# A change to a kernel

A Trainium2 kernel in Tile. Each change is traced through the code before it is run; then its result is given, and at the end why.

## The inputs

From the reference program:

~~~python
D_MODEL = 1024
BATCH = 1
SEQ = 512
DEPTH = 1
CHUNK = 64
Q_BLOCK = 128
ROPE_THETA = 500000.0
EPS = 1e-6
NEG = -1e30
MLA_HEADS = 8
MLA_Q_LORA = 384
MLA_KV_LORA = 256
MLA_NOPE = 64
MLA_ROPE = 32
MLA_V = 64
DSA_HEADS = 8
DSA_HEAD_DIM = 64
DSA_ROT = DSA_HEAD_DIM // 4
IDX_HEADS = 8
IDX_DIM = 64
IDX_ROT = IDX_DIM // 4
DSA_TOPK_MAX = 256
N_GROUPS = 8
EXPERTS_PER_GROUP = 4
N_EXPERTS = N_GROUPS * EXPERTS_PER_GROUP
EXPERT_FF = 256
TOPK_IN_GROUP = 2
IN_SIZES = (
    MLA_Q_LORA,
    MLA_KV_LORA,
    MLA_ROPE,
    DSA_HEADS * DSA_HEAD_DIM,
    DSA_HEADS * DSA_HEAD_DIM,
    DSA_HEADS * DSA_HEAD_DIM,
    IDX_HEADS * IDX_DIM,
    IDX_DIM,
    IDX_HEADS,
    D_MODEL,
    D_MODEL,
)
IN_WIDTH = sum(IN_SIZES)
N_META = 16
CONV_WIDTH = D_MODEL
CONV_KERNEL = 31
RWKV_HEAD = 64
RWKV_HEADS = D_MODEL // RWKV_HEAD
RWKV_WIDTH = RWKV_HEADS * RWKV_HEAD
DECAY_LORA = 64
ICLR_LORA = 64
GATE_LORA = 160
D_FF = 2816
FFN_KERNEL = 3
ALPHA = (2.0 * DEPTH) ** 0.25
def setup_inputs(seed=0):
    out = dict(first_inputs(seed))
    for name, value in second_inputs(seed + 1).items():
        if name != "x":
            out[name + "_2"] = value
    return out
def setup_inputs(seed=0):
    import zlib
    import numpy as np
    out = dict(_drawn_inputs(seed))
    spreads = {}
    factors = {'mla_q_norm_g': 2.944, 'b_router_group': 2.857, 'b_router_expert': 3.609}
    for name, (base, spread) in spreads.items():
        noise = np.random.default_rng([zlib.crc32(name.encode()), seed]).standard_normal(out[name].shape)
        drawn = base * np.exp(spread * noise) if base else spread * noise
        out[name] = __import__('jax').numpy.asarray(drawn.astype(out[name].dtype))
    for name, factor in factors.items():
        out[name] = (out[name] * factor).astype(out[name].dtype)
    return out
~~~

## The kernel

This version passes the check below. Parts that the changes do not touch are left out, as marked.

~~~python
import math
from contextlib import ExitStack
import numpy as np
import concourse.bass as bass
import concourse.tile as tile
from concourse import mybir
from concourse.bass import ds
from concourse._compat import with_exitstack
F32 = mybir.dt.float32
F32R = mybir.dt.float32r
I32 = mybir.dt.int32
AF = mybir.ActivationFunctionType
OP = mybir.AluOpType
PSUM = bass.MemoryType.PSUM
# ... lines 15 to 21 left out
def _constants():
# ... lines 23 to 64 left out
    c["id32"] = np.tile(np.eye(32, dtype=np.float32), (4, 1))
# ... lines 66 to 79 left out
def tile_blocks(ctx: ExitStack, tc: tile.TileContext, a, out, dbg=None):
    nc = tc.nc
    V, A, G, TE, SY = nc.vector, nc.scalar, nc.gpsimd, nc.tensor, nc.sync
# ... lines 83 to 134 left out
        V.tensor_tensor(l, r, h, op=OP.subtract)
# ... lines 136 to 143 left out
    def wtile1(src, kt, n):
        hs, ls = [], []
        step = 1024 // n
        for k0 in range(0, kt, step):
# ... lines 148 to 153 left out
            hs += [h[:, k * n:(k + 1) * n] for k in range(m)]
            ls += [l[:, k * n:(k + 1) * n] for k in range(m)]
        return hs, ls
    def load_w(w, c0, n, kt=8):
        return wtile1(lambda a_, b_, dst: SY.dma_start(dst, kview(w)[:, a_:b_, c0:c0 + n]), kt, n)
    def mm3(o, lh, ll, rh, rl, start, stop):
        TE.matmul(o, lh, rh, start=start, stop=False)
        TE.matmul(o, lh, rl, start=False, stop=False)
        TE.matmul(o, ll, rh, start=False, stop=stop)
# ... lines 163 to 167 left out
        V.tensor_scalar(s, x, mul, eps, op0=OP.mult, op1=OP.add)
# ... lines 169 to 177 left out
        A.activation(y, x, AF.Sqrt, scale=mul, bias=epst[eps][:p])
        V.reciprocal(y, y)
        return y
    def vectors(name, parts):
        n = sum(sum(k for _, k in rows) for rows in parts)
# ... lines 183 to 185 left out
        for rows in parts:
            w = sum(k for _, k in rows)
            r = U("T", "vecr", n=128)
            if any(src.shape[0] % 128 for src, _ in rows):
# ... lines 190 to 204 left out
    (gmix, gq, gkv, gff), _ = vectors("vec1", [[(a["norm_mix_g"][0], 8), (a["mla_q_norm_g"][0], 3),
# ... lines 206 to 208 left out
    HH, HL = ([U("H", n_, F32R)[:, :512] for _ in range(8)] for n_ in ("hh", "hl"))
# ... lines 210 to 249 left out
        V.tensor_tensor(t[0], x1, co, op=OP.mult)
        V.tensor_tensor(t[1], x_2, si, op=OP.mult)
        V.tensor_tensor(t[2], x_2, co, op=OP.mult)
        V.tensor_tensor(t[3], x1, si, op=OP.mult)
# ... lines 254 to 271 left out
    for bp in range(2):
        for s in range(2):
            b = 2 * bp + s
            for i, (ci, c0, c1) in enumerate(((0, 0, 256), (1, 0, 128), (1, 128, 256), (2, 24, 152))):
                j = U("J", "junk")
                A.activation(j[:, :c1 - c0], CN[ci, bp][:, s, c0:c1], AF.Square,
# ... lines 278 to 300 left out
    for bp in range(2):
        for s in range(2):
            b = 2 * bp + s
            for ci, c0, c1, r_ in ((0, 0, 256, rq), (1, 0, 128, rq), (1, 128, 256, rk), (2, 24, 152, rk)):
                v_ = CN[ci, bp][:, s, c0:c1]
                V.tensor_scalar(v_, v_, r_[:, b:b + 1], None, op0=OP.mult)
    cq, ck = [], []
    for lst, gv, f, ci, c0 in ((cq, gq, 0, 0, 0), (cq, gq, 1, 0, 128), (cq, gq, 2, 1, 0),
                               (ck, gkv, 0, 1, 128), (ck, gkv, 1, 2, 24)):
        p = ps("tp")
        for b in range(4):
            TE.transpose(p[:, b * 128:(b + 1) * 128], CN[ci, b // 2][:, b % 2, c0:c0 + 128], ident)
# ... lines 313 to 315 left out
    def heads_fm(c0, tag, name):
        wh, wl = load_w(w_in, c0, 256)
# ... lines 318 to 336 left out
    for bi in (1, 2, 3):
        nk = 128 * (bi + 1)
        sc, wk = (ua.tile([128, nk], F32, name=f"{n_}{bi}") for n_ in ("sc", "wk"))
        for h in range(8):
            if h % 2 == 0:
                pq = [ps("sps", n=nk) for _ in range(2)]
# ... lines 343 to 364 left out
    def attention(bi, qf, kf, v, mask, scale, o_sb):
        nk = 128 * (bi + 1)
        po = ps("po")
        for f in range(2):
            ptbs, ss = [], [ps("sps", n=nk) for _ in range(2)]
# ... lines 370 to 397 left out
    for c0, nn, src in ((0, 8, a["b_router_group"][0]), (8, 32, a["b_router_expert"][0])):
        SY.dma_start(brt[:, c0:c0 + nn], bass.AP(tensor=src.tensor, offset=src.offset, ap=[[0, 128], [1, nn]]))
    cdr = a["conv_dw_2"][0].rearrange("j c -> (j c)")
    (ln_g, ln_b, mus, w0h, a0h, k_k, k_a, r_k, lxg, lxb, cdb, clg, clb, bgh, l1g, l1b, _, _), vec2 = vectors("vec2", [
# ... lines 402 to 409 left out
        V.tensor_scalar(v_, v_, 0.5, None, op0=OP.mult)
    mu1, k_ah, k_a1 = (cp.tile([128, n_], F32, name=f"vec3{i}") for i, n_ in enumerate((27, 8, 8)))
    V.tensor_scalar(mu1, mus, -1.0, 1.0, op0=OP.mult, op1=OP.add)
    V.tensor_scalar(k_ah, k_a, 0.5, None, op0=OP.mult)
# ... lines 414 to 479 left out
    def mla_attn(qkv):
        qT, kT, va = qkv
        o_sb = [U("O", "oa") for _ in range(2)]
# ... lines 483 to 499 left out
    def dsa_attn(qkv):
        qT, kT, vb = qkv
        o_sb = [U("O", "ob") for _ in range(2)]
# ... lines 503 to 540 left out
        V.tensor_tensor(YA[f], py, YA[f], op=OP.mult)
# ... lines 542 to 564 left out
    def logits(bp, c):
# ... lines 566 to 581 left out
        for b in range(2):
            for f in range(2):
                TE.matmul(plg[:, b * 40:(b + 1) * 40], t[:, (2 * b + f) * 128:(2 * b + f + 1) * 128], wrt[:, 2 * c + f],
                          start=(c == 0 and b == 0 and f == 0), stop=(c == 3 and f == 1), skip_group_check=True)
# ... lines 586 to 663 left out
        V.reduce_max(m, v, axis=X)
        o = st(name + "o", n)
        V.tensor_tensor(o, v, m.to_broadcast([128, 4, n]), op=OP.is_equal)
        V.tensor_tensor(o, o, C(down)[:, None, :].to_broadcast([128, 4, n]), op=OP.mult)
        k = st(name + "k", 1)
        V.reduce_max(k, o, axis=X)
        V.tensor_tensor(o, o, k.to_broadcast([128, 4, n]), op=OP.is_equal)
# ... lines 671 to 680 left out
    V.scalar_tensor_tensor(ig2, o1, LOW, ig, op0=OP.mult, op1=OP.add)
# ... lines 682 to 688 left out
    V.tensor_tensor(d4, o1, o2, op=OP.add)
# ... lines 690 to 718 left out
    V.tensor_tensor(ex, gl, gm.to_broadcast([128, 4, 8]), op=OP.subtract)
    A.activation(ex, ex, AF.Exp)
    sg_ = st("sgr", 1)
    V.reduce_sum(sg_, ex, axis=X)
    V.reciprocal(sg_, sg_)
    w1, w2, e2 = st("w1", 1), st("w2", 1), st("e2x", 1)
    V.tensor_tensor(e2, m2, m1, op=OP.subtract)
    A.activation(e2, e2, AF.Exp)
    V.tensor_scalar(w1, e2, 1.0, None, op0=OP.add)
    V.reciprocal(w1, w1)
    V.tensor_tensor(w2, w1, e2, op=OP.mult)
    V.tensor_tensor(w1, w1, sg_, op=OP.mult)
    V.tensor_tensor(w2, w2, sg_, op=OP.mult)
    c4 = st("c4", 4)
    V.tensor_tensor(c4, o1, w1.to_broadcast([128, 4, 4]), op=OP.mult)
    V.tensor_tensor(d4, o2, w2.to_broadcast([128, 4, 4]), op=OP.mult)
    V.tensor_tensor(c4, c4, d4, op=OP.add)
    spread(Cw, c4)
# ... lines 737 to 740 left out
    def gather(pr_, oh):
# ... lines 742 to 752 left out
        for s in range(2):
            hs, e = slice(64 * s, 64 * s + 64), 4 + 2 * pr_ + s
            A.activation(cw[hs, 1:3], pt[hs, e:e + 33:32], AF.Copy)
# ... lines 756 to 770 left out
    def pair(pr_, cw, XG):
        wg, wu, wd = load_pair(pr_) if pr_ else first
        pg = ps("pg")
        for c0, w in ((0, wg), (256, wu)):
            for k in range(8):
                for s in range(2):
                    TE.matmul(pg[s * 64:(s + 1) * 64, c0:c0 + 256], XG[k][:, s * 64:(s + 1) * 64],
# ... lines 778 to 788 left out
            py = ps("py")
# ... lines 790 to 799 left out
    first = load_pair(0)
# ... lines 801 to 813 left out
    with tc.If(nmax > _CAP):
# ... lines 815 to 819 left out
        with tc.For_i(0, E_, 1) as ei:
# ... lines 821 to 827 left out
            for r in range(4):
# ... lines 829 to 837 left out
                for k in range(8):
# ... lines 839 to 844 left out
                    TE.matmul(pg[:, 0:256], xg, wg[k // 2][:, k % 2 * 256:k % 2 * 256 + 256], start=(k == 0), stop=(k == 7), skip_group_check=True)
                    TE.matmul(pg[:, 256:512], xg, wu[k // 2][:, k % 2 * 256:k % 2 * 256 + 256], start=False, stop=(k == 7), skip_group_check=True)
# ... lines 847 to 866 left out
                    py = ps("py")
# ... lines 868 to 876 left out
    def meta_rows():
        mt = [U("T", "meta")[:16] for _ in range(2)]
# ... lines 879 to 916 left out
    gfin = [U("X", "gfin") for _ in range(2)]
# ... lines 918 to 920 left out
    TY = 12
    xl, HH, HL = [], [], []
    def entry_stats(b):
        xl.append([U("A", "xl") for _ in range(2)])
# ... lines 925 to 934 left out
        V.tensor_tensor(s2, s2, sv, op=OP.add)
# ... lines 936 to 940 left out
        A.activation(xl[b][1], xl[b][1], AF.Identity, scale=rn[:, 0:1], bias=rn[:, 1:2])
# ... lines 942 to 981 left out
    def m2ps(n=264):
        return [m1ps()[:, :n] for _ in range(2)]
    def m1ps():
        return pp.tile([128, 512], F32, name="m2", tag="m2", bufs=4)
    def xps():
        return pxy.tile([128, 512], F32, name="x", tag="x", bufs=2)
# ... lines 988 to 1000 left out
    def wcols(w, c0):
        return wtile([(slice(0, 8), slice(0, 128), kview(w)[:, :, c0:c0 + 128])], 8, 128)
# ... lines 1003 to 1051 left out
        A.activation(d, d, AF.Tanh, scale=0.5)
        V.tensor_scalar(d, d, 0.5, 0.5, op0=OP.mult, op1=OP.add)
# ... lines 1054 to 1066 left out
    def c4(t):
        return t.rearrange("p (c t) -> p c t", c=4)
    def c8(t):
        return t.rearrange("p (c t) -> p c t", c=8)
    ARI = [UX("ARI", "ARI", 1024, 2) for _ in range(2)]
    LL = UX("LL", "LL", 2048)
    Q0S = [UX("Q0", "Q0", 256, 2) for _ in range(2)]
    SI = [UX("SI", "SI", 128, 3) for _ in range(3)]
# ... lines 1075 to 1079 left out
    G.memset(LL[64:128], 0.0)
# ... lines 1081 to 1086 left out
    LL = c8(LL)
    def stage_p(j, z):
# ... lines 1089 to 1092 left out
        for q in range(3):
            c0 = R0 + 1024 * q + 128 * j
            wh, wl = wcols(w2, c0)
# ... lines 1096 to 1104 left out
        for p0, c0 in ((0, 0), (64, 128)):
            V.tensor_tensor(lwl[p0:p0 + 64, c0:c0 + 128], lr[p0:p0 + 64, c0:c0 + 128], lwh[p0:p0 + 64, c0:c0 + 128],
# ... lines 1107 to 1117 left out
        for o, lo_, c0 in ((pw, lo_w, 0), (pa, lo_a, 128)):
            for s in range(2):
                cs_ = slice(s * 264, (s + 1) * 264)
                TE.matmul(o[s], lwh[:, c0:c0 + 128], lo_[:, cs_], start=True, stop=False)
                TE.matmul(o[s], lwl[:, c0:c0 + 128], lo_[:, cs_], start=False, stop=True)
# ... lines 1123 to 1125 left out
        A.activation(lw, lw, AF.Copy, scale=-0.5 * math.exp(-0.5), bias=-0.5 * math.exp(-0.5))
# ... lines 1127 to 1129 left out
        A.activation(an, ka, AF.Copy, scale=-0.5, bias=-0.5)
        A.activation(ka, ka, AF.Identity, scale=k_ah[:, jj], bias=k_a1[:, jj])
        z.lw, z.an, z.ka = lw, an, ka
    def stage_x(j, z):
# ... lines 1134 to 1136 left out
        V.tensor_tensor_scan(lw, smask, lw, 0.0, op0=OP.mult, op1=OP.add)
# ... lines 1138 to 1142 left out
        A.activation(iP, lw, AF.Exp, scale=-1.0)
        sq = P1("sq")
        A.activation(sq, k_, AF.Square, scale=k_k[:, jj])
        for s in range(2):
            s_ = slice(s * 264, (s + 1) * 264)
            pn = xps()[:, :264]
# ... lines 1149 to 1152 left out
        BK = [c4(UX("BK", "BK", 512, 2)) for _ in range(2)]
# ... lines 1154 to 1156 left out
        for i in range(2):
            t0 = 16 + 256 * i
            kc = c4(k_[:, t0:t0 + 256])
            V.scalar_tensor_tensor(AR[i][:, :, 3, 1:64], kc[:, :, 1:], k_k[:, jj], c4(P_[:, t0:t0 + 256])[:, :, :63],
                                   op0=OP.mult, op1=OP.mult)
            A.activation(AR[i][:, :, 3, 0:1], kc[:, :, 0:1], AF.Copy, scale=k_k[:, jj])
            V.tensor_tensor(AR[i][:, :, 1], c4(r_[:, t0:t0 + 256]), c4(P_[:, t0:t0 + 256]), op=OP.mult)
# ... lines 1164 to 1168 left out
        V.tensor_tensor(t, t, sq, op=OP.mult)
        k2 = z.ka
        V.tensor_tensor(k2, k_, k2, op=OP.mult)
        for src, o64 in ((t, 0), (k2, 64)):
            for i in range(2):
                t0 = 16 + 256 * i
                V.tensor_tensor(BK[i][:, :, o64:o64 + 64], c4(src[:, t0:t0 + 256]), c4(iP[:, t0:t0 + 256]), op=OP.mult)
            V.tensor_tensor(BK0[:, o64 // 2:o64 // 2 + 16], src[:, 0:16], iP[:, 0:16], op=OP.mult)
        SA = [c8(UX("SA", "SA", 512, 2)) for _ in range(2)]
        QQ = [UX("QQ", "QQ", 1024, 2).rearrange("p (c x n) -> p c x n", c=4, n=64) for _ in range(2)]
        for i in range(2):
            pp_ = [c4(xps()) for _ in range(2)]
            for c in range(4):
                for h in range(2):
                    hs = slice(h * 64, (h + 1) * 64)
                    TE.matmul(pp_[h][:, c], BK[i][hs, c], AR[i][hs, c, 1::2], start=True, stop=True)
            for h in range(2):
                V.tensor_tensor(QQ[i][:, :, 1 + h], pp_[h][:, :, 0:64],
                                C("cmask")[:, None, 64:128].to_broadcast([128, 4, 64]), op=OP.mult)
                V.tensor_tensor(SA[h][:, 4 * i:4 * i + 4], pp_[h][:, :, 64:128],
                                C("cmask")[:, None, 0:64].to_broadcast([128, 4, 64]), op=OP.mult)
            pt = c4(xps())
            for c in range(4):
                TE.transpose(pt[:, c], BK[i][:, c], ident)
            A.activation(QQ[i][:, :, 0::3], pt.rearrange("p c (h n) -> p c h n", h=2), AF.Copy)
        p0 = xps()
        Q0 = z.Q0 = Q0S[j % 2]
        SC0 = S1("SC0")[:64].rearrange("p (h t) -> p h t", h=2)
        for h in range(2):
            p = p0[:64, h * 64:(h + 1) * 64]
            TE.matmul(p, BK0[h * 64:(h + 1) * 64], AR0[h * 64:(h + 1) * 64], start=True, stop=True)
            V.tensor_tensor(SC0[:, h], p, C("cmask0", 64), op=OP.mult)
            A.activation(Q0[:64, 64 + 64 * h:96 + 64 * h], SC0[:, h, 32:64], AF.Copy)
        WV0 = z.WV0 = S1("WV0").rearrange("p (h v) -> p h v", h=2)
        G.memset(WV0[:64], 0.0)
        pv = p0[:, 128:256]
        TE.matmul(pv[0:16, 0:128], v_[:, 0:16], C("cen"), start=True, stop=True)
        A.activation(WV0[32:48], pv[0:16, 0:128].rearrange("p (h v) -> p h v", h=2), AF.Copy)
        pv = c4(xps())
        for c in range(4):
            TE.matmul(pv[:, c], v_[:, 16 + 128 * c:144 + 128 * c], C("cen"), start=True, stop=True)
        for o in range(2):
            A.activation(LL[64:128, o::2, 64:192], pv[o * 64:(o + 1) * 64], AF.Copy)
        V.scalar_tensor_tensor(r_, r_, r_k[:, jj], k2, op0=OP.mult, op1=OP.mult)
        bv = z.bv = UX("bv", "bv", N2, 2)
        for s in range(2):
            pb = xps()
            s_ = slice(s * 264, (s + 1) * 264)
            TE.matmul(pb[:, :264], C("blk"), r_[:, s_], start=True, stop=True)
            V.tensor_tensor(bv[:, s_], pb[:, :264], v_[:, s_], op=OP.mult)
        pt = p0[:, 256:384]
        TE.transpose(pt[:64, 0:128], BK0, ident)
        A.activation(Q0[:64].rearrange("p (x n) -> p x n", n=64)[:, 0::3],
                     pt[:64, 0:128].rearrange("p (h n) -> p h n", h=2), AF.Copy)
        RT = c8(UX("RT", "RT", 1024))
        for i in range(2):
            p = c4(xps())
            for c in range(4):
                TE.transpose(p[:64, c], AR[i][:, c, 3], ident)
            for h in range(2):
                hs = slice(h * 64, (h + 1) * 64)
                A.activation(RT[hs, 4 * i:4 * i + 4, hs], p[:64, :, hs], AF.Copy)
        p = c8(xps())
        for c in range(8):
            for h in range(2):
                TE.matmul(p[h * 64:(h + 1) * 64, c], SA[h][64:128, c], LL[64:128, c, 64 + 64 * h:128 + 64 * h],
                          start=True, stop=True, tile_position=(64, h * 64))
        for h in range(2):
            hs = slice(h * 64, (h + 1) * 64)
            A.activation(RT[hs, :, 64 - h * 64:128 - h * 64], p[hs], AF.Copy)
        p = xps()
        for h in range(2):
            TE.matmul(p[h * 64:(h + 1) * 64, 0:64], SC0[32:64, h], WV0[32:64, h],
                      start=True, stop=True, tile_position=(32, h * 64))
        LV0 = u2.tile([128, 64], F32, name="LV0", bufs=2)
        A.activation(LV0, p[:, 0:64], AF.Copy)
        NX = UX("NX", "NX", 512, 3).rearrange("p (c w t) -> p c w t", c=8, w=2)
        NX0 = S1("NX0")[:, :64].rearrange("p (w t) -> p w t", w=2)
        id32 = C("id32")
        G.memset(NX0[:, 0], 0.0)
        for h in range(2):
            for q in range(2):
                qs, po_ = slice(q * 32, q * 32 + 32), h * 64 + q * 32
                A.activation(NX[po_:po_ + 32, :, 0], SA[h][qs, :, q * 32:q * 32 + 32], AF.Copy)
            V.tensor_copy(NX0[h * 64:h * 64 + 32, 0], SC0[0:32, h, 0:32])
        for st_ in range(5):
            first, last = st_ == 0, st_ == 4
            w0_, w1_ = int(last), 1 if first else 2
# ... lines 1257 to 1274 stand in the diff
            first, last = st_ == 0, st_ == 3
            w0_, w1_ = int(last), 1 if first else 2
            NT = S1("NT0")[:, :32]
            V.transpose(NT, NX0[:, 0])
            p = p0[:, 64 * st_:64 * st_ + 64].rearrange("p (w t) -> p w t", w=2)
            for q in range(4):
                qs = slice(32 * q, 32 * q + 32)
                TE.matmul(p[qs, w0_:w1_], NT[qs], NX0[qs, w0_:w1_], start=True, stop=True,
                          tile_position=(32 * q, 32 * q))
            nx = S1("NX0")[:, :64].rearrange("p (w t) -> p w t", w=2)
            if first:
                V.tensor_tensor(nx[:, 1], NX0[:, 0], id32, op=OP.add)
            else:
                V.tensor_tensor(nx[:, 1], p[:, 1], NX0[:, 1], op=OP.add)
            if not last:
                A.activation(nx[:, 0], p[:, 0], AF.Copy)
            NX0 = nx
        XT = c8(S2("XT"))
        V.transpose(XT, NX[:, :, 1])
        X64 = c8(UX("X64", "X64", 512))
        No = c8(S2("No"))
        G.memset(X64, 0.0)
        for h in range(2):
            for q in range(2):
                ps_ = slice(h * 64 + q * 32, h * 64 + q * 32 + 32)
                A.activation(X64[ps_, :, q * 32:q * 32 + 32], NX[ps_, :, 1], AF.Copy)
            A.activation(No[h * 64:h * 64 + 32], SA[h][0:32, :, 32:64], AF.Copy)
        p = c8(xps())
        for c in range(8):
            for h in range(2):
                lo, hi = slice(h * 64, h * 64 + 32), slice(h * 64 + 32, h * 64 + 64)
                TE.matmul(p[hi, c, 0:32], No[lo, c], XT[lo, c], start=True, stop=True,
                          tile_position=(h * 64, h * 64 + 32))
        ZT = c8(S2("ZT"))
        for h in range(2):
            hi = slice(h * 64 + 32, h * 64 + 64)
            A.activation(ZT[hi], p[hi, :, 0:32], AF.Copy)
        p = c8(xps())
        for c in range(8):
            for h in range(2):
                lo, hi = slice(h * 64, h * 64 + 32), slice(h * 64 + 32, h * 64 + 64)
                TE.matmul(p[lo, c, 0:32], ZT[hi, c], NX[hi, c, 1], start=True, stop=True,
                          tile_position=(h * 64 + 32, h * 64))
        for h in range(2):
            lo = slice(h * 64, h * 64 + 32)
            A.activation(X64[lo, :, 32:64], p[lo, :, 0:32], AF.Copy)
        p = xps()
        for h in range(2):
            TE.matmul(p[h * 64:h * 64 + 32, 0:64], NX0[h * 64:h * 64 + 32, 1], LV0[h * 64:h * 64 + 32],
                      start=True, stop=True, tile_position=(h * 64, h * 64))
        for h in range(2):
            A.activation(WV0[:32, h], p[h * 64:h * 64 + 32, 0:64], AF.Copy)
        for i in range(2):
# ... lines 1328 to 1338 stand in the diff
                p = c4(xps())
                hc = slice(128 * h, 128 * h + 128)
                for c in range(4):
                    TE.matmul(p[:, c], LL[:, 4 * i + c, hc], QQ[i].rearrange("p c x n -> p c (x n)")[:, c, hc],
                              start=True, stop=True)
                ks, vs = slice(64 * h, 64 * h + 64), slice(64 - 64 * h, 128 - 64 * h)
                V.tensor_tensor(GE[i][ks, :, h], p[ks],
                                AR[i].rearrange("p c x n -> p c (x n)")[ks, :, 64 * h:64 * h + 128], op=OP.add)
                A.activation(GE[i][vs, :, h], p[vs], AF.Copy)
    def stage_y(j, z):
        jj = slice(j, j + 1)
        Yt = u2.tile([128, 576], F32, name="Yt", tag="Y", bufs=3).rearrange("p (c v) -> p c v", c=9)
        for g in range(3):
            p = yps()[:, :384].rearrange("p (c h v) -> p c h v", c=3, h=2)
            for i in range(3):
                c = 3 * g + i - 1
                for h in range(2):
                    if c < 0:
                        TE.matmul(p[:, i, h], z.Q0[:64, 128 * h:128 * h + 128], z.WV0[:64, h], start=True, stop=True)
                    else:
                        TE.matmul(p[:, i, h], z.GE[c // 4][:, c % 4, h], S[:, 64 * h:64 * h + 64], start=True, stop=True)
                if c < 7:
                    S = SI[(c + 1) % 3]
                    pc_ = z.PC[:, c:c + 1] if c >= 0 else z.PC[:, 8:9]
                    V.tensor_scalar(S[0:64, 0:64], p[0:64, i, 0], pc_[0:64], None, op0=OP.mult)
                    A.activation(S[64:128, 64:128], p[64:128, i, 1], AF.Copy, scale=pc_[64:128])
            for h in range(2):
                ts = slice(64 - 64 * h, 128 - 64 * h)
                A.activation(Yt[ts, 3 * g:3 * g + 3], p[ts, :, h], AF.Copy)
        sq = u2.tile([128, 576], F32, name="sqy", tag="Y", bufs=3).rearrange("p (c v) -> p c v", c=9)
        A.activation(sq, Yt, AF.Square)
        vs = u2.tile([128, 9], F32, name="vs", bufs=2)
        V.reduce_sum(vs, sq, axis=X)
        rr = rsqrt(vs, 9, 1.0 / 64, 64e-5)
        V.tensor_tensor(Yt, Yt, rr[:, :, None].to_broadcast([128, 9, 64]), op=OP.mult)
        o = UX("Yo", "orw", N2, 1)
        for c0, c1 in ((0, 1), (1, 9)):
            pt = c8(yps())
            for c in range(c0, c1):
                for h in range(2):
                    hs, ts = slice(64 * h, 64 * h + 64), slice(64 - 64 * h, 128 - 64 * h)
                    TE.matmul(pt[hs, c - c0], Yt[ts, c], ident[ts, ts], start=True, stop=True,
                              tile_position=(64 - 64 * h, 64 * h))
            if c0:
                V.scalar_tensor_tensor(o[:, 16:], pt.rearrange("p c t -> p (c t)"), lxg[:, jj], z.bv[:, 16:],
                                       op0=OP.mult, op1=OP.add)
            else:
                V.scalar_tensor_tensor(o[:, :16], pt[:, 0, :16], lxg[:, jj], z.bv[:, :16], op0=OP.mult, op1=OP.add)
        gh, gl = z.g
        for s in range(2):
            s_ = slice(s * 264, (s + 1) * 264)
            pg = yps()[:, :264]
            mm3(pg, gh[:, :128], gl, lo_g[0][:, s_], lo_g[1][:, s_], True, False)
            TE.matmul(pg, gh[:96, 128:], lo_x[:96, s_], start=False, stop=True)
            V.scalar_tensor_tensor(o[:, s_], o[:, s_], lxb[:, jj], pg, op0=OP.add, op1=OP.mult)
        if j < 7:
            SY.dma_start(ORW[j], o)
        else:
            z.os = CVT("osh", F32R)[:, TY:], CVT("osl", F32R)[:, TY:]
            halve(o[:, TY:], *z.os)
        if dbg:
            dbg(f"orw{j}", o)
    def conv_tile(f):
        wh, wl = wcols(w2, 1024 + 128 * f)
        p = m2ps()
        fm_mm(p, wh, wl, HH, HL)
        th = TH("th")
        for q, t in hv(p, th):
            A.activation(t, q, AF.Tanh, scale=0.5)
        wh, wl = wcols(w2, 128 * f)
        p = m2ps()
        fm_mm(p, wh, wl, HH, HL)
        for q, t in hv(p, th):
            V.scalar_tensor_tensor(t, t, 1.0, q, op0=OP.add, op1=OP.mult)
        cv = CVT("cv")
        with at("t", f):
            V.tensor_scalar(cv[:, TY:], th[:, TY:], cdw[:, f, 30:31], cdb[:, f:f + 1], op0=OP.mult, op1=OP.add)
            for d in range(1, 31):
                lo = max(TY, d)
                V.scalar_tensor_tensor(cv[:, lo:], th[:, lo - d:N2 - d], cdw[:, f, 30 - d:31 - d], cv[:, lo:],
# ... lines 1419 to 1432 left out
    def ln_fm(ts, body, order):
        hs = [[t[:, s * M2:(s + 1) * M2] for t in ts] for s in range(2)]
        rd = [None] * 2
        for step, s in order:
            if step == 0:
                pm = m1ps()[:, :M2]
                for f, t in enumerate(hs[s]):
                    TE.matmul(pm, onesD, t, start=(f == 0), stop=(f == 7))
                for t in hs[s]:
                    V.tensor_tensor(t, t, pm, op=OP.subtract)
            elif step == 1:
                pv = m1ps()[:, :M2]
                for f, t in enumerate(hs[s]):
# ... lines 1446 to 1451 left out
            else:
                for f, t in enumerate(hs[s]):
# ... lines 1454 to 1477 left out
    zs = [Z() for _ in range(8)]
# ... lines 1479 to 1514 left out
        A.activation(t, t, AF.Silu, scale=clg[:, f:f + 1], bias=clb[:, f:f + 1])
# ... lines 1516 to 1541 left out
        V.tensor_tensor(YR[f], sg, YR[f], op=OP.add)
# ... lines 1543 to 1548 left out
    def wo_half(f, s, wh, wl):
        p = m1ps()[:, :M2]
        cs, hs = slice(s * M2, (s + 1) * M2), slice(TY + s * M2, TY + (s + 1) * M2)
# ... lines 1552 to 1554 left out
        V.scalar_tensor_tensor(t, HH[f][:, hs], AL, p, op0=OP.mult, op1=OP.add)
        V.scalar_tensor_tensor(t, HL[f][:, hs], AL, t, op0=OP.mult, op1=OP.add)
    for f0, n in ((0, 1), (1, 1), (2, 1), (3, 1), (4, 1), (5, 1), (6, 2)):
        w = [wcols(a["w_o_2"][0], 128 * f) for f in range(f0, f0 + n)]
        H1 += [U("R", "h1")[:, :TYN] for _ in range(n)]
# ... lines 1560 to 1562 left out
    HH, HL = ([U("H", n_, F32R) for _ in range(8)] for n_ in ("hh", "hl"))
# ... lines 1564 to 1598 left out
    g2, b2 = ([U("R", n_)[:, :512] for _ in range(2)] for n_ in ("g2", "b2"))
# ... lines 1600 to 1619 left out
    for c0, c1 in ((0, 4), (4, 7), (7, 9), (9, 11)):
        if c1 == 11:
            WD = {}
            for k in range(2 * (c1 - c0)):
                for q in range(2):
                    r = TH("wdr")[:, :512]
                    SY.dma_start(r, kd[:, 2 * c0 + k, 512 * q:512 * q + 512])
# ... lines 1627 to 1630 left out
        for c in range(c0, c1):
# ... lines 1632 to 1641 left out
        if c1 < 11:
            for q in range(2):
                pq = [t[:, i] for t in (q2ps(), q2ps()) for i in range(2)]
                for k0 in range(0, nk, 2):
                    kk = 2 * c0 + k0
# ... lines 1647 to 1686 left out
~~~

## The check

Each version is built for the chip and then run in the instruction-level simulator with its race detector on. The run must end, and the outputs must be finite and agree with the reference within bounds. A version can fail by a data race, a semaphore race, a deadlock, NaN or inf, wrong values, a read of memory that it has not written, or a refusal by the build. The simulator fills memory that was never written with NaN and refuses most reads of bytes that still belong to an earlier tile. Tile gives a tile its slot at its first write; tiles of one tag take their slots in the order in which the code first writes them, while other ready work may be reordered; a deadlock over slots is found when the kernel is built. The race detector takes semaphore waits and drains, with what follows from them, as order. Queue order serves between TensorE's matmuls and transposes, except in the row-tile case below; on another engine it does not order a compute instruction's write after an earlier compute instruction's read, whatever the distance. It also counts as data races, when nothing orders them, two engines on one PSUM bank and 32-partition quadrant, reads included; two matmuls from different row tiles of one tiling mode into one bank and quadrant; and two Pool instructions in which different Q7 cores both read or both write the same 16 partitions, the cores being counted from each operand's start partition. A wait on an engine's compute instruction covers its earlier compute instructions. Most reads of SBUF or PSUM bytes last written under another tensor's name are refused, padding included.

## Change 1, to the kernel above

~~~diff
--- before.py
+++ after.py
@@ -1257,18 +1257,25 @@
             NT = c8(S2("NT"))
             V.transpose(NT, NX[:, :, 0])
             p = xps().rearrange("p (c w t) -> p c w t", c=8, w=2)
-            for c in range(8):
-                for q in range(4):
-                    qs = slice(32 * q, 32 * q + 32)
-                    TE.matmul(p[qs, c, w0_:w1_], NT[qs, c], NX[qs, c, w0_:w1_], start=True, stop=True,
-                              tile_position=(32 * q, 32 * q))
+            for c0 in (0, 4):
+                for one in range(1 if first else 2):
+                    for i in range(4):
+                        for q in range(4):
+                            c, go = c0 + i, 0 if first else i
+                            u, o = (q, (q + go) % 4) if st_ % 2 else ((q + go) % 4, q)
+                            us, os_ = slice(32 * u, 32 * u + 32), slice(32 * o, 32 * o + 32)
+                            if one:
+                                TE.matmul(p[os_, c, 1], id32[us], NX[us, c, 1], start=False, stop=True,
+                                          tile_position=(32 * u, 32 * o), skip_group_check=True)
+                            else:
+                                TE.matmul(p[os_, c, w0_:w1_], NT[us, c], NX[us, c, w0_:w1_], start=True, stop=first,
+                                          tile_position=(32 * u, 32 * o), skip_group_check=True)
             nx = UX("NX", "NX", 512, 3).rearrange("p (c w t) -> p c w t", c=8, w=2)
             if first:
                 V.tensor_tensor(nx[:, :, 1], NX[:, :, 0], id32[:, None, :].to_broadcast([128, 8, 32]), op=OP.add)
+                A.activation(nx[:, :, 0], p[:, :, 0], AF.Copy)
             else:
-                V.tensor_tensor(nx[:, :, 1], p[:, :, 1], NX[:, :, 1], op=OP.add)
-            if not last:
-                A.activation(nx[:, :, 0], p[:, :, 0], AF.Copy)
+                A.activation(nx[:, :, w0_:], p[:, :, w0_:], AF.Copy)
             NX = nx
         p0 = xps()
         for st_ in range(4):
@@ -1328,11 +1335,13 @@
             p = c4(xps())
             for c in range(4):
                 for h in range(2):
-                    hs = slice(h * 64, (h + 1) * 64)
-                    TE.matmul(p[hs, c], X64[hs, 4 * i + c], RT[hs, 4 * i + c], start=True, stop=True,
-                              tile_position=(h * 64, h * 64))
-            A.activation(LL[0:64, 4 * i:4 * i + 4, 0:128], p[0:64], AF.Copy)
-            V.tensor_copy(LL[0:64, 4 * i:4 * i + 4, 128:256], p[64:128])
+                    hs, o = slice(h * 64, (h + 1) * 64), 64 * (h ^ (c % 2))
+                    TE.matmul(p[o:o + 64, c], X64[hs, 4 * i + c], RT[hs, 4 * i + c], start=True, stop=True,
+                              tile_position=(h * 64, o))
+            L4 = LL[0:64, 4 * i:4 * i + 4].rearrange("p (c two) (x n) -> p c (two x) n", two=2, x=2)
+            p = p.rearrange("p (c two) n -> p c two n", two=2)
+            A.activation(L4[:, :, 0::3], p[0:64], AF.Copy)
+            V.tensor_copy(L4[:, :, 1:3], p[64:128])
         GE = z.GE = [UX("GE", "GE", 1024, 4).rearrange("p (c h n) -> p c h n", c=4, h=2) for _ in range(2)]
         for i in range(2):
             for h in range(2):
~~~

### Trace

1. The diff, hunk by hunk.
 - Hunk 1, doubling loop `for st_ in range(5)`: the product matmuls get a new order and new tile positions `(32*u, 32*o)`. A second pass `if one` adds `id32[us]` times `NX[us, c, 1]` with `start=False`. Buffers are `p` (one `xps()` tile, tag x, bufs=2, 512 fp32), NT, NX and the constant id32.
 - Hunk 1, evacuation: the VectorE add of `p[:, :, 1]` and `NX[:, :, 1]` goes. One `A.activation(nx[:, :, w0_:], p[:, :, w0_:], AF.Copy)` takes its place, and for `first` the copy of slot 0 moves into that branch.
 - Hunk 2: the LL product's output half becomes `o = 64 * (h ^ (c % 2))`, and the evacuation goes through `L4` with `0::3` and `1:3`. Buffers are one `xps()` bank, X64, RT and LL.

2. Names and operands. Does id32 have its bytes before the loop? `c["id32"] = np.tile(np.eye(32...), (4, 1))` is [128, 32], so each quadrant holds an identity. `id32 = C("id32")` stands above the loop, and the passing code already reads it across 128 partitions. `id32[us]` and `NX[us, c, 1]` both start at partition 32u, matching row tile 32u, and the output starts at 32o, matching column tile 32o. The operands are SBUF in and PSUM out, so they are legal.

3. Is the rotation itself consistent? At st_=0, `go` is 0, so u=o=q. At st_=1 (odd), u=q and o=(q+i)%4, so block q of chunk c lands in quadrant q+i. At st_=2 (even), u=(q+i)%4 and o=q, which brings it back. At st_=3 it rotates out again, and st_=4 returns it. NT comes from a VectorE transpose in 32×32 blocks, so each block stays with its partitions. NX after st_=4 is therefore in its original layout. The placement closes well.

4. Slots read by the evacuation. At st_=0, w0_=0 and w1_=1; slot 0 is written by matmuls and copied, and nx slot 1 is made by VectorE. At st_=1..3, w0_:w1_ is 0:2, and both slots are written and copied. At st_=4 the range is 1:2, and only slot 1 is written and copied. Nothing unwritten is read here.

5. Hunk 2 indices. LL is viewed as [128, 8, 256]; `LL[0:64, 4i:4i+4]` splits into c, two (step 256), x (step 128) and n. Merging (two x) gives four slots of step 128, so the view is regular. For even c, h=0 writes the low half and h=1 the high half. For odd c, h=1 writes low and h=0 high. `L4[:, :, 0::3]` picks (two=0, x=0) and (two=1, x=1), which is what `p[0:64]` holds. `L4[:, :, 1:3]` picks (0, x=1) and (1, x=0), which is what `p[64:128]` holds. The values land correctly, and ACT and DVE read different quadrants of the bank.

6. Does anything order the matmuls of hunk 1 that share an output quadrant? `p = xps().rearrange("p (c w t) -> p c w t", c=8, w=2)` is 8·2·32 = 512 fp32, exactly 2 KiB in one bank. By hand at st_=1, c0=0, one=0:
 - i=0: (u,o) = (0,0), (1,1), (2,2), (3,3).
 - i=1: (0,1), (1,2), (2,3), (3,0).
 - i=2: (0,2), (1,3), (2,0), (3,1).
 - i=3: (0,3), (1,0), (2,1), (3,2).

 Quadrant 0 of this bank is written by row tile 0 for c=0, row tile 96 for c=1, row tile 64 for c=2 and row tile 32 for c=3. The columns differ, but the Trainium skill (PSUM page) says that two TensorE writes from different row tiles of one tiling mode into one bank × quadrant collide, and that disjoint columns do not help. Queue order serves between TensorE instructions except across row tiles. The printed loop has no other engine's instruction between these matmuls for TensorE to wait on, and Tile leaves two TensorE instructions to queue order alone. The removed form had u=o=q, one row tile per quadrant, so the conflict is new. At st_=2 it is the same: o=q takes u=(q+i)%4, so quadrant 0 receives row tiles 0, 32, 64 and 96. At st_=0 alone the loop is clean. This is a data race on the first `stage_x`, at st_=1, with no schedule dependence.

7. Does hunk 2 have the same shape? `p = c4(xps())` is one bank. With c=0, h=0 writes o=0 from row tile 0. With c=1, h=1 writes o=64·(1^1)=0 from row tile 64. Both write quadrants 0 and 1 of the same bank, and nothing stands between them. The upper half mirrors this: c=0, h=1 and c=1, h=0 both give o=64. So a second instance of the race exists, later in the stage. The earlier QQ/SA product avoids this by giving each h its own `xps()`, through `pp_[h]`.

8. Do the accumulating matmuls add to the product? The product uses `start=True`, and the `one` pass runs only after all four i. The Trainium skill (PSUM page) says that a first matmul clears the written bits of the whole bank over the quadrants it writes, and that a matmul without the flag overwrites where the bit is clear. For quadrant 0 at st_=1, c0=0: the product of c=0 sets its bits, then the starts of c=1, 2 and 3 clear them. When `one` reaches c=0, the bits of `p[os_, 0, 1]` are clear, so `NX[us, 0, 1]` overwrites the product instead of adding to it. Of the four chunks only c=3, whose start came last, accumulates. For c0=4 the starts clear again, though c=0..3 have no later matmul there, so their data stays; c=4..6 lose their product and c=7 is right. `skip_group_check=True` silences the group check, so that check does not stop this. Slot 1 of the inverse is then wrong for six of eight chunks: a second, independent fault in the values, finite rather than NaN.

9. Neighbours and waits. The removed VectorE add leaves ACT as the only reader of `p` for st_≥1, and its wait on the last TensorE write covers the earlier ones. NX keeps three buffers with the same number of tiles, so slot order is unchanged. The tag x ring sees the same allocation count. No deadlock arises from the printed lines, and no semaphore is handled by hand.

10. Weighing. The build has no visible reason to refuse: tile positions match the operands' partitions, each output fits a bank, and the view for `L4` is regular. Two faults are certain: the unordered row tiles in one bank and quadrant (steps 6 and 7), and the lost accumulation (step 8). The race is met during the first `stage_x` at st_=1, while the wrong values would show only when outputs are compared at the end of the run. The forecast is therefore a data race reported in the simulator at the doubling matmuls, with wrong values behind it.

Verdict before the run: it fails with a data race (chance of passing: 3 in 100).

### Result

The version failed with a data race.

~~~text
PsumBankConflict: PSUM bank conflict (core 0): PE WRITE(x_9430) and the earlier PE WRITE(x_9430) both use PSUM bank 4, partitions 32-63, and nothing orders them: the earlier instruction is PE instruction #4545 and engine PE is only synchronized with PE instructions through #4527. PSUM collision: two Tensor Engine matmuls from different row tiles (stationary operands at SBUF partitions 32 and 0, tiling mode 32x32) write the same PSUM bank quadrant (partitions 32-63 and 32-63) without ordering. The PE array runs different row tiles of one tiling mode concurrently; on trn2 this is NRT error 1004 (PSUM_COLLISION) at 4 or more fp32 columns per matmul and silently wrong sums at 1-2 columns.
Prior Instruction I-9432 :  PE Matmult out=[dt.float32@x_9430_set+16384:[[512, 32], [1, 64]]] in=[dt.float32@NX_9425_set+16384:[[512, 32], [1, 64]], dt.float32@NT_9428_set+8192:[[256, 32], [1, 32]]] start_tensor_calc=True stop_tensor_calc=False tile_size=(32, 32) tile_position=(32, 32) 
Current Instruction I-9435 :  PE Matmult out=[dt.float32@x_9430_set+16448:[[512, 32], [1, 64]]] in=[dt.float32@NX_9425_set+64:[[512, 32], [1, 64]], dt.float32@NT_9428_set+32:[[256, 32], [1, 32]]] start_tensor_calc=True stop_tensor_calc=False tile_size=(32, 32) tile_position=(0, 32) 
~~~

## Trying a fix

Step 6 found this race: PE #4545 (I-9435, row tile 0, chunk 1) and I-9432 (row tile 32, chunk 0) both write bank 4, partitions 32-63, of x_9430. Steps 7 and 8 name the like slip in the LL product and the repeated starts. The repair tried here gives each bank and quadrant one row tile and, in the doubling loop, one start.

~~~diff
--- before.py
+++ after.py
@@ -1257,24 +1257,23 @@
             NT = c8(S2("NT"))
             V.transpose(NT, NX[:, :, 0])
-            p = xps().rearrange("p (c w t) -> p c w t", c=8, w=2)
-            for c0 in (0, 4):
-                for one in range(1 if first else 2):
-                    for i in range(4):
-                        for q in range(4):
-                            c, go = c0 + i, 0 if first else i
+            p = [xps()[:, :256].rearrange("p (c w t) -> p c w t", c=4, w=2) for _ in range(2)]
+            for one in range(1 if first else 2):
+                for i in range(4):
+                    for q in range(4):
+                        for k in range(2):
+                            c, go = 4 * k + i, 0 if first else k
                             u, o = (q, (q + go) % 4) if st_ % 2 else ((q + go) % 4, q)
                             us, os_ = slice(32 * u, 32 * u + 32), slice(32 * o, 32 * o + 32)
                             if one:
-                                TE.matmul(p[os_, c, 1], id32[us], NX[us, c, 1], start=False, stop=True,
+                                TE.matmul(p[k][os_, i, 1], id32[us], NX[us, c, 1], start=False, stop=True,
                                           tile_position=(32 * u, 32 * o), skip_group_check=True)
                             else:
-                                TE.matmul(p[os_, c, w0_:w1_], NT[us, c], NX[us, c, w0_:w1_], start=True, stop=first,
+                                TE.matmul(p[k][os_, i, w0_:w1_], NT[us, c], NX[us, c, w0_:w1_], start=(i == 0), stop=first,
                                           tile_position=(32 * u, 32 * o), skip_group_check=True)
             nx = UX("NX", "NX", 512, 3).rearrange("p (c w t) -> p c w t", c=8, w=2)
             if first:
                 V.tensor_tensor(nx[:, :, 1], NX[:, :, 0], id32[:, None, :].to_broadcast([128, 8, 32]), op=OP.add)
-                A.activation(nx[:, :, 0], p[:, :, 0], AF.Copy)
-            else:
-                A.activation(nx[:, :, w0_:], p[:, :, w0_:], AF.Copy)
+            for k in range(2):
+                A.activation(nx[:, 4 * k:4 * k + 4, w0_:w1_], p[k][:, :, w0_:w1_], AF.Copy)
             NX = nx
         p0 = xps()
@@ -1333,14 +1332,14 @@
             A.activation(WV0[:32, h], p[h * 64:h * 64 + 32, 0:64], AF.Copy)
         for i in range(2):
-            p = c4(xps())
+            p = [xps()[:, :256].rearrange("p (c n) -> p c n", c=2) for _ in range(2)]
             for c in range(4):
                 for h in range(2):
                     hs, o = slice(h * 64, (h + 1) * 64), 64 * (h ^ (c % 2))
-                    TE.matmul(p[o:o + 64, c], X64[hs, 4 * i + c], RT[hs, 4 * i + c], start=True, stop=True,
+                    TE.matmul(p[c % 2][o:o + 64, c // 2], X64[hs, 4 * i + c], RT[hs, 4 * i + c], start=True, stop=True,
                               tile_position=(h * 64, o))
             L4 = LL[0:64, 4 * i:4 * i + 4].rearrange("p (c two) (x n) -> p c (two x) n", two=2, x=2)
-            p = p.rearrange("p (c two) n -> p c two n", two=2)
-            A.activation(L4[:, :, 0::3], p[0:64], AF.Copy)
-            V.tensor_copy(L4[:, :, 1:3], p[64:128])
+            for k in range(2):
+                A.activation(L4[:, :, 3 * k], p[k][0:64], AF.Copy)
+                V.tensor_copy(L4[:, :, 1 + k], p[k][64:128])
         GE = z.GE = [UX("GE", "GE", 1024, 4).rearrange("p (c h n) -> p c h n", c=4, h=2) for _ in range(2)]
         for i in range(2):
~~~

Each bank now has one rotation per step, so every quadrant has one row tile; the LL product puts even and odd chunks in separate banks. One start per bank and quadrant leaves later products overwriting and the identity pass adding. Two x tiles live at once match bufs=2 and the older pp_ pair, so a slot deadlock is unlikely. The remaining risks are slot 0 read with stop=False and an ordering between steps that the printed lines do not show. Chance of passing: 84 in 100.

The patched version passed the check.

The pass shows no race in the doubling loop or the LL product and values within bounds; the patched version was not run on a chip. It cures both faults, though no run tested the `start=(i == 0)` or LL edit alone. Four rotations shrink to two, and each step now holds both `x` buffers. The cause says "PE #4545 (I-9435"; the message gives #4545 to the earlier instruction, I-9432.

## Why change 1 failed

The rule is in the message and on the PSUM page of the Trainium skill: two row tiles of one tiling mode may not write one bank and quadrant unordered. In the passing kernel the row and column tiles were both q in the doubling loop and both `h * 64` in the LL product, so each quadrant of a bank had one row tile. A chip would be harmed: each of the two named matmuls writes 64 columns, and the page measured error 1004 at 4 or more.

The trace in hindsight. Step 6 decided it; its list for st_=1 contains (1,1) at i=0 and (0,1) at i=1, the reported pair, although its example was quadrant 0.

Step 7's second collision, in the LL product, and step 8's lost accumulation both follow from the printed lines, but the failing run stopped before showing either. The patched version has neither. In it only the product at `i == 0` starts in each bank and quadrant, so no start falls between a product and its `one` matmul, and `c % 2` picks the bank of the LL product. The pass bears out the placement of step 3 only indirectly, since the rotation now goes by bank; the slots of step 5, which the patch writes one at a time, keep their meaning.

To carry over. When matmuls are moved to other tile positions, list which row tiles write each PSUM bank and 32-partition quadrant; more than one of one tiling mode without a wait or an explicit drain between them is a collision even at disjoint columns. When accumulation is also deferred, check that no other `start=True` falls in that bank and quadrant between the product and the adding matmul.
